# Two-layer transformer trunk with differential, sliding-window and latent attention heads

A Trainium2 kernel in Tile, and a series of changes to it. Each change is traced through the code, then its result is given.

The kernel runs two layers over 512 tokens of width 2048: pre-norm, gated attention of three kinds, output projection, post-norm and residual add. ScalarE and VectorE split the projection operands into high and low F32R parts, and `three` sums three partial products in PSUM. `stream` loads weight rows into `raw` tiles and splits them into `whi` and `wlo`; `sweep` issues the matmuls into the four `psg` banks and calls `lanes.tick()`. Each tick advances the attention generators of two lanes, which use the `psa` banks "b0" and "b1" and tagged slots of the pool `w2`. PE keeps the order of the code under `tc.manual_schedule`, while slots by tag and generated semaphores order the other engines.

## The inputs

The reference program's inputs, by name, type and shape:

~~~text
x: float32 [1, 512, 2048]
positions: int32 [1, 512]
pre_norm_w: float32 [2, 2048]
post_norm_w: float32 [2, 2048]
w_in: float32 [2, 2048, 5952]
diff_lambda_q1: float32 [2, 64]
diff_lambda_k1: float32 [2, 64]
diff_lambda_q2: float32 [2, 64]
diff_lambda_k2: float32 [2, 64]
diff_subln_w: float32 [2, 128]
sink_logits: float32 [2, 16]
mla_q_norm_w: float32 [2, 512]
mla_kv_norm_w: float32 [2, 512]
w_uq: float32 [2, 512, 768]
w_ukv: float32 [2, 512, 1024]
w_out: float32 [2, 2048, 2048]
~~~

## The kernel

This version passes the check below.

~~~python
import math
from collections import deque
from contextlib import ExitStack, nullcontext
import numpy as np
import concourse.bass as bass
import concourse.tile as tile
from concourse import mybir
from concourse.masks import make_identity
from concourse._compat import with_exitstack
F32 = mybir.dt.float32
F32R = mybir.dt.float32r
I32 = mybir.dt.int32
AF = mybir.ActivationFunctionType
ALU = mybir.AluOpType
AX = mybir.AxisListType
P = 128
S = 512
NB = S // P
DM = 2048
KT = DM // P
DEPTH = 2
NEG = -1e30
EPS = 1e-6
SUB_EPS = 1e-5
MAGIC = 12582912.0
RSQRT_SEED = 0x5F3759DF
A_Q, A_K, A_V, A_G = 0, 512, 1024, 1536
B_Q, B_K, B_G = 2048, 3072, 3328
C_Q, C_KV, C_KR, C_G = 4352, 4864, 5376, 5440
_NAMES = ["x", "positions", "pre_norm_w", "post_norm_w", "w_in", "diff_lambda_q1",
          "diff_lambda_k1", "diff_lambda_q2", "diff_lambda_k2", "diff_subln_w", "sink_logits",
          "mla_q_norm_w", "mla_kv_norm_w", "w_uq", "w_ukv", "w_out"]
def two_pi_pieces():
    from fractions import Fraction
    two_pi = Fraction("6.28318530717958647692528676655900576839433879875021")
    out, rest = [], two_pi
    for gran in (10, 23, 36):
        part = Fraction(int(rest * 2 ** gran), 2 ** gran)
        out.append(float(part))
        rest -= part
    out.append(float(rest))
    return out
class Lanes:
    def __init__(self):
        self.now = 0.0
        self.queue = deque()
        self.lane = [None, None]
    def add(self, fn, *args):
        task = {"make": lambda lane: fn(lane, *args), "ready": 0.0, "until": None, "done": False}
        self.queue.append(task)
        return task
    def step(self, i):
        if self.lane[i] is None:
            if not self.queue:
                return False
            task = self.queue.popleft()
            task["gen"] = task["make"](i)
            self.lane[i] = task
        task = self.lane[i]
        if task["ready"] > self.now or (task["until"] is not None and not task["until"]()):
            return False
        task["until"] = None
        try:
            got = next(task["gen"])
        except StopIteration:
            task["done"] = True
            self.lane[i] = None
            return True
        if callable(got):
            task["until"] = got
        else:
            task["ready"] = self.now + got
        return True
    def tick(self):
        for i in range(2):
            self.step(i)
    def finish(self, *tasks):
        while not all(t["done"] for t in tasks):
            if not (self.step(0) | self.step(1)):
                ready = [t["ready"] for t in self.lane if t is not None and t["ready"] > self.now]
                assert ready, "a lane waits for something that is issued later"
                self.now = min(ready)
    def finish_until(self, cond):
        while not cond():
            if not (self.step(0) | self.step(1)):
                ready = [t["ready"] for t in self.lane if t is not None and t["ready"] > self.now]
                assert ready, "a lane waits for something that is issued later"
                self.now = min(ready)
@with_exitstack
def trunk(ctx: ExitStack, tc: tile.TileContext, ins, inv_freq, out):
    nc = tc.nc
    PS = bass.MemoryType.PSUM
    const = ctx.enter_context(tc.tile_pool(name="const", bufs=1))
    w2 = ctx.enter_context(tc.tile_pool(name="w2", bufs=1))
    wraw = ctx.enter_context(tc.tile_pool(name="wraw", bufs=N_RAW))
    wsp = ctx.enter_context(tc.tile_pool(name="wsp", bufs=N_SPLIT))
    small = ctx.enter_context(tc.tile_pool(name="small", bufs=12))
    layer_c = ctx.enter_context(tc.tile_pool(name="layer_c", bufs=1))
    psg = ctx.enter_context(tc.tile_pool(name="psg", bufs=4, space=PS))
    psa = ctx.enter_context(tc.tile_pool(name="psa", bufs=2, space=PS))
    dram = ctx.enter_context(tc.tile_pool(name="dram", bufs=1, space=bass.MemoryType.DRAM))
    def slot(name, tag, dt=F32, shape=(P, S)):
        return w2.tile(list(shape), dt, name=name, tag=tag, bufs=SLOTS[tag])
    def bank(name, lane):
        return psa.tile([P, S], F32, name=name, tag=f"b{lane}")
    def sm(name, n=4, dt=F32):
        return small.tile([P, n], dt, name=name, tag=f"sm{n}")
    lanes = Lanes()
    V = nc.vector
    A = nc.scalar
    def mm(out_, a, b, start, stop):
        lanes.now += max(0.107, 0.417e-3 * math.prod(b.shape[1:]))
        nc.tensor.matmul(out_, a, b, start=start, stop=stop, skip_group_check=True)
    def transpose(out_, in_):
        lanes.now += 0.107
        nc.tensor.transpose(out_, in_, ident)
    def split(hi, lo, src, scale=None):
        if scale is None:
            A.copy(hi, src)
            V.tensor_tensor(lo, src, hi.bitcast(F32), op=ALU.subtract)
        else:
            A.activation(hi, src, AF.Copy, scale=scale)
            V.scalar_tensor_tensor(lo, src, scale, hi.bitcast(F32), op0=ALU.mult, op1=ALU.subtract)
    def rsqrt(x, name, n=4):
        y, u = sm(name, n), sm("rsq_u", n)
        V.tensor_scalar(u.bitcast(I32), x.bitcast(I32), 1, None, op0=ALU.arith_shift_right)
        V.tensor_scalar(y.bitcast(I32), u.bitcast(I32), -1, RSQRT_SEED, op0=ALU.mult, op1=ALU.add)
        for _ in range(3):
            V.tensor_tensor(u, y, y, op=ALU.mult)
            V.scalar_tensor_tensor(u, u, -0.5, x, op0=ALU.mult, op1=ALU.mult)
            V.scalar_tensor_tensor(y, u, 1.5, y, op0=ALU.add, op1=ALU.mult)
        return y
    ident = const.tile([P, P], F32, name="ident")
    make_identity(nc, ident)
    act_hi = const.tile([P, 2, KT, 256], F32R, name="act_hi")
    act_lo = const.tile([P, 2, KT, 256], F32R, name="act_lo")
    ones_r = const.tile([P, P], F32R, name="ones_r")
    ones_f = const.tile([P, 2], F32, name="ones_f")
    nc.gpsimd.memset(ones_f, 1.0)
    A.activation(ones_r, ident, AF.Copy, scale=0.0, bias=1.0)
    causal = const.tile([P, S], F32, name="causal")
    nc.gpsimd.memset(causal, 0.0)
    nc.gpsimd.affine_select(out=causal[:, 384:512], in_=causal[:, 384:512], pattern=[[-1, P]],
                            compare_op=ALU.is_ge, fill=NEG, base=0, channel_multiplier=1)
    band = const.tile([P, 256], F32, name="band")
    nc.gpsimd.memset(band, 0.0)
    nc.gpsimd.affine_select(out=band[:, 0:128], in_=band[:, 0:128], pattern=[[1, P]],
                            compare_op=ALU.is_gt, fill=NEG, base=0, channel_multiplier=-1)
    nc.gpsimd.affine_select(out=band[:, 128:256], in_=band[:, 128:256], pattern=[[-1, P]],
                            compare_op=ALU.is_ge, fill=NEG, base=0, channel_multiplier=1)
    x_mid = dram.tile([S, DM], F32, name="x_mid")
    y_spill = [dram.tile([P, 8, S], F32, name=f"y_spill{l}") for l in range(DEPTH)]
    tabs = [const.tile([P, NB, 64], F32, name=n) for n in ("cos_k", "sin_k", "cos_q", "sin_q")]
    def rope_tables():
        cos_k, sin_k, cos_q, sin_q = tabs
        pos_i = sm("pos_i", NB, I32)
        nc.gpsimd.dma_start(out=pos_i, in_=ins["positions"].rearrange("b (m p) -> p (b m)", p=P))
        pos = sm("pos", NB)
        V.tensor_copy(pos, pos_i)
        freq = slot("freq", "et", shape=(P, 32))
        nc.gpsimd.dma_start(out=freq, in_=inv_freq.partition_broadcast(P))
        H = 32 * NB
        ang, r, t = (slot(n, "gy", shape=(P, H)) for n in ("ang", "red", "tmp"))
        for m in range(NB):
            V.tensor_scalar(ang[:, 32 * m:32 * m + 32], freq, pos[:, m:m + 1], None, op0=ALU.mult)
        pc = two_pi_pieces()
        ks = []
        V.tensor_copy(r, ang)
        for e in (22, 11, 0):
            k = slot("k", "gy", shape=(P, H))
            V.tensor_scalar(t, r, 1.0 / (2 * math.pi * 2.0 ** e), MAGIC, op0=ALU.mult, op1=ALU.add)
            V.tensor_scalar(k, t, -MAGIC, None, op0=ALU.add)
            if e:
                for j in range(3):
                    V.scalar_tensor_tensor(r, k, -pc[j] * 2.0 ** e, r, op0=ALU.mult, op1=ALU.add)
            ks.append(k)
        V.tensor_copy(r, ang)
        for lev, j in ((0, 0), (1, 0), (0, 1), (2, 0), (1, 1), (0, 2), (2, 1), (1, 2), (0, 3), (2, 2)):
            V.scalar_tensor_tensor(r, ks[lev], -pc[j] * 2.0 ** (22, 11, 0)[lev], r,
                                   op0=ALU.mult, op1=ALU.add)
        V.tensor_scalar(t, r, 1.0 / (2 * math.pi), MAGIC, op0=ALU.mult, op1=ALU.add)
        V.tensor_scalar(t, t, -MAGIC, None, op0=ALU.add)
        for j in range(3):
            V.scalar_tensor_tensor(r, t, -pc[j], r, op0=ALU.mult, op1=ALU.add)
        lim = 3.1415925
        V.tensor_scalar(r, r, lim, -lim, op0=ALU.min, op1=ALU.max)
        V.tensor_scalar(t, r, -1.0, None, op0=ALU.mult)
        V.tensor_tensor(t, t, r, op=ALU.max)
        V.tensor_scalar(t, t, -1.0, math.pi / 2, op0=ALU.mult, op1=ALU.add)
        rv, tv = (z.rearrange("p (m f) -> p m f", f=32) for z in (r, t))
        A.activation(cos_k[:, :, 0:32], tv, AF.Sin)
        A.activation(sin_k[:, :, 32:64], rv, AF.Sin)
        V.tensor_copy(cos_k[:, :, 32:64], cos_k[:, :, 0:32])
        V.tensor_scalar(sin_k[:, :, 0:32], sin_k[:, :, 32:64], -1.0, None, op0=ALU.mult)
        V.tensor_scalar(cos_q, cos_k, 0.125, None, op0=ALU.mult)
        V.tensor_scalar(sin_q, sin_k, 0.125, None, op0=ALU.mult)
    def rope(dst, src, m, heads, scaled, dup=False):
        co, si = (tabs[2], tabs[3]) if scaled else (tabs[0], tabs[1])
        n = heads * 64
        t = slot("rope", "et")[:, 0:n]
        sv = src.rearrange("p (h d) -> p h d", d=64)
        tv = t.rearrange("p (h d) -> p h d", d=64)
        V.tensor_tensor(tv[:, :, 0:32], sv[:, :, 32:64],
                        si[:, m:m + 1, 0:32].broadcast_to([P, heads, 32]), op=ALU.mult)
        V.tensor_tensor(tv[:, :, 32:64], sv[:, :, 0:32],
                        si[:, m:m + 1, 32:64].broadcast_to([P, heads, 32]), op=ALU.mult)
        V.tensor_tensor(sv, sv, co[:, m:m + 1, :].broadcast_to([P, heads, 64]), op=ALU.mult)
        if dup:
            dv = dst.rearrange("p (h u d) -> p h u d", u=2, d=64)
            V.tensor_tensor(dv[:, :, 0, :], sv, tv, op=ALU.add)
            V.tensor_tensor(dv[:, :, 1, :], sv, tv, op=ALU.add)
        else:
            V.tensor_tensor(dst, src, t, op=ALU.add)
    ahead = [False]
    def stream(w, segs, nk, C, rows=0):
        for k0 in range(0, nk, 2):
            raw = wraw.tile([P, 2, S], F32, name="raw", tag="raw")
            c = 0
            for off, width in segs:
                nc.sync.dma_start(
                    out=raw[:, :, c:c + width],
                    in_=w[rows + k0 * P:rows + (k0 + 2) * P, off:off + width].rearrange("(k p) c -> p k c", p=P))
                c += width
            for i in range(2):
                hi = wsp.tile([P, S], F32R, name="whi", tag="whi")[:, 0:C]
                lo = wsp.tile([P, S], F32R, name="wlo", tag="wlo")[:, 0:C]
                with (tc.high_priority() if ahead[0] else nullcontext()):
                    split(hi, lo, raw[:, i, 0:C])
                yield k0 + i, hi, lo
    def three(out_ap, a, b, first, last):
        (ah, al), (bh, bl) = a, b
        mm(out_ap, ah, bh, start=first, stop=False)
        mm(out_ap, ah, bl, start=False, stop=False)
        mm(out_ap, al, bh, start=False, stop=last)
    def sweep(tiles, nk, jobs, after=None):
        def run(group):
            for job in jobs:
                for n, t in group:
                    job(t, n == 0, n == nk - 1)
            for n, t in group:
                if after:
                    after(n)
            lanes.tick()
        held = []
        for n, t in enumerate(tiles):
            held.append((n, t))
            if n in (0, nk - 2):
                continue
            run(held)
            held = []
    def act(k):
        return act_hi[:, :, k, :], act_lo[:, :, k, :]
    def act_block(k, m):
        c = slice((m % 2) * P, (m % 2) * P + P)
        return act_hi[:, m // 2, k, c], act_lo[:, m // 2, k, c]
    def cut(pair, j, n=P):
        return pair[0][:, j * n:(j + 1) * n], pair[1][:, j * n:(j + 1) * n]
    def gbanks(n):
        return [psg.tile([P, S], F32, name="g", tag="g") for _ in range(n)]
    def gemm_tok(block, w, segs, C, nk=KT, ms=range(NB), kruns=None, before=None, after=None):
        ps = gbanks(len(ms))
        def tiles():
            for k0, cnt in kruns or ((0, nk),):
                for k, hi, lo in stream(w, segs, cnt, C, k0 * P):
                    if before:
                        before(k0 + k)
                    yield k0 + k, hi, lo
        sweep(tiles(), nk, [lambda t, a, z, p=p, m=m: three(p[:, 0:C], block(t[0], m), t[1:], a, z)
                            for p, m in zip(ps, ms)], after)
        return ps
    def gemm_T(rows, w, segs, nk=KT):
        ps = gbanks(4)
        sweep(stream(w, segs, nk, S), nk,
              [lambda t, a, z, p=p, j=j: three(p, cut(t[1:], j), rows(t[0]), a, z) for j, p in enumerate(ps)])
        return ps
    def silu(ps, gate):
        t = slot("tanh", "et")
        A.activation(t, ps, AF.Tanh, scale=0.5)
        V.scalar_tensor_tensor(gate, t, 1.0, ps, op0=ALU.add, op1=ALU.mult)
    def stack_q(lane, tag, tok_tiles, c0):
        t = bank("qT", lane)
        for m in range(NB):
            transpose(t[:, m * P:(m + 1) * P], tok_tiles[m][:, c0:c0 + P])
        e, o = slot("qe", tag, F32R), slot("qo", tag, F32R)
        A.copy(e[0:64], t[0:64])
        A.copy(o[64:128], t[64:128])
        V.tensor_tensor(e[64:128], t[0:64], e[0:64].bitcast(F32), op=ALU.subtract)
        V.tensor_tensor(o[0:64], t[64:128], o[64:128].bitcast(F32), op=ALU.subtract)
        return e, o
    def dup_k(lane, tok_tiles, c0, tag="k"):
        t = bank("kT", lane)
        for m in range(NB):
            transpose(t[:, m * P:(m + 1) * P], tok_tiles[m][:, c0:c0 + P])
        hi, lo = slot("kh", tag, F32R), slot("kl", tag, F32R)
        split(hi, lo, t)
        return hi, lo
    def prob_slots(lane):
        a, b, d = (slot("p", f"p{lane}") for _ in range(3))
        return [a[:, 0:128], b[:, 0:256], a[:, 128:512], d]
    def causal_AV(lane, probs, v):
        def turn(js):
            t = bank("pT", lane)
            base = 0
            for j in js:
                for i in range(j, NB):
                    transpose(t[:, base + (i - j) * P:base + (i - j + 1) * P], probs[i][:, j * P:(j + 1) * P])
                base += (NB - j) * P
            hi, lo = slot("pTh", f"pT{lane}", F32R), slot("pTl", f"pT{lane}", F32R)
            split(hi[:, 0:base], lo[:, 0:base], t[:, 0:base])
            return hi, lo
        def use(js, pair):
            base = 0
            for j in js:
                n = (NB - j) * P
                c = slice(base, base + n)
                three(o[:, j * P:S], v(j), (pair[0][:, c], pair[1][:, c]), j == 0, j == 2)
                base += n
        last = turn((0,))
        yield L_SPLIT
        o = bank("oT", lane)
        for prev, js in (((0,), (1, 3)), ((1, 3), (2,))):
            use(prev, last)
            last = turn(js)
            yield L_SPLIT
        use((2,), last)
        return o
    def softmax_rows(p, scores, n, mask, scale=None):
        mx, nm, den, rec = (sm(z, 1) for z in ("mx", "nm", "den", "rec"))
        V.tensor_tensor_reduce(p, scores, mask, 1.0, -3e38, op0=ALU.add, op1=ALU.max, accum_out=mx)
        if scale is None:
            V.tensor_scalar(nm, mx, -1.0, None, op0=ALU.mult)
            A.activation(p, p, AF.Exp, bias=nm, accum_out=den)
        else:
            V.tensor_scalar(nm, mx, scale, -1.0, op0=ALU.mult, op1=ALU.mult)
            A.activation(p, p, AF.Exp, bias=nm, scale=scale, accum_out=den)
        V.reciprocal(rec, den)
        return rec
    def col_sums(t, sq):
        for m in range(NB):
            mm(t[:, 2 * m:2 * m + 2], sq[:, m * P:(m + 1) * P], ones_f, start=m == 0, stop=m == NB - 1)
        return t[:, 0:2 * NB].rearrange("p (m u) -> p m u", u=2)[:, :, 0]
    def diagonals(r, tag):
        rh, rl = sm("rh", NB, F32R), sm("rl", NB)
        V.tensor_copy(rh, r)
        V.tensor_tensor(rl, r, rh.bitcast(F32), op=ALU.subtract)
        dh, dl = slot("dh", tag, F32R), slot("dl", tag, F32R)
        eye = ident.rearrange("p (o k) -> p o k", o=1).broadcast_to([P, NB, P])
        for d, z in ((dh, rh.bitcast(F32)), (dl, rl)):
            V.tensor_tensor(d.rearrange("p (m k) -> p m k", k=P), eye,
                            z.rearrange("p (m o) -> p m o", o=1).broadcast_to([P, NB, P]), op=ALU.mult)
        return dh, dl
    def spread(t, diag):
        mm(t, ones_r, diag[0], start=True, stop=False)
        mm(t, ones_r, diag[1], start=False, stop=True)
    def layer_constants(l):
        c = {}
        for n, name, w in (("qnw", "mla_q_norm_w", 4), ("kvnw", "mla_kv_norm_w", 4)):
            c[n] = layer_c.tile([P, w], F32, name=f"{n}{l}")
            nc.gpsimd.dma_start(out=c[n], in_=ins[name][l].rearrange("(k p) -> p k", p=P))
        lam_init = 0.8 - 0.6 * math.exp(-0.3 * l)
        sub = layer_c.tile([P, 1], F32, name=f"sub{l}")
        nc.gpsimd.dma_start(out=sub, in_=ins["diff_subln_w"][l].rearrange("(p o) -> p o", o=1))
        V.tensor_scalar(sub, sub, 0.5 * (1.0 - lam_init), None, op0=ALU.mult)
        sink = layer_c.tile([P, 16], F32, name=f"sink{l}")
        nsink = layer_c.tile([P, 16], F32, name=f"nsink{l}")
        nc.gpsimd.dma_start(out=sink, in_=ins["sink_logits"][l].partition_broadcast(P))
        V.tensor_scalar(nsink, sink, -1.0, None, op0=ALU.mult)
        lt = slot("lam_in", "et", shape=(P, 4, 64))
        for i, n in enumerate(("q1", "k1", "q2", "k2")):
            nc.gpsimd.dma_start(out=lt[:, i, :], in_=ins["diff_lambda_" + n][l].partition_broadcast(P))
        d, junk = sm("lam_d", 2), slot("lam_j", "et", shape=(P, 64))
        for i in range(2):
            V.tensor_tensor(junk, lt[:, 2 * i, :], lt[:, 2 * i + 1, :], op=ALU.mult)
            V.tensor_reduce(d[:, i:i + 1], junk, axis=AX.X, op=ALU.add)
        A.activation(d, d, AF.Exp)
        nlam = layer_c.tile([P, 1], F32, name=f"nlam{l}")
        V.tensor_tensor(nlam, d[:, 1:2], d[:, 0:1], op=ALU.subtract)
        V.tensor_scalar(nlam, nlam, -lam_init, None, op0=ALU.add)
        c.update(sub=sub, sink=sink, nsink=nsink, nlam=nlam)
        return c
    def row_scale(ssp):
        ss = sm("ss", 1)
        V.tensor_reduce(ss, ssp, axis=AX.X, op=ALU.add)
        V.tensor_scalar(ss, ss, 1.0 / DM, EPS, op0=ALU.mult, op1=ALU.add)
        return rsqrt(ss, "r", 1)
    def pre_norm(lane, m, xs, prew):
        ssp = sm("ssp")
        for n in range(4):
            sq = slot("sq", f"pT{lane}")
            A.activation(sq, xs[n], AF.Square, accum_out=ssp[:, n:n + 1])
        r = row_scale(ssp)
        h = []
        for n in range(4):
            h.append(slot("h", f"p{lane}"))
            V.scalar_tensor_tensor(h[n], xs[n], r, prew[n], op0=ALU.mult, op1=ALU.mult)
        yield L_NORM
        c = slice((m % 2) * P, (m % 2) * P + P)
        for n in range(4):
            t = bank("hT", lane)
            for j in range(4):
                transpose(t[:, j * P:(j + 1) * P], h[n][:, j * P:(j + 1) * P])
            split(act_hi[:, m // 2, 4 * n:4 * n + 4, c], act_lo[:, m // 2, 4 * n:4 * n + 4, c],
                  t.rearrange("p (k x) -> p k x", x=P))
            if n == 1:
                yield L_ROWS
        yield L_SPLIT
    def norm_rows(name, l, *tags):
        rows = []
        for n in range(4):
            rows.append(slot(name, tags[n % len(tags)]))
            nc.gpsimd.dma_start(out=rows[n], in_=ins[name][l, n * S:(n + 1) * S].partition_broadcast(P))
        return rows
    def layer(l, c, norms):
        w_in, w_out, w_uq, w_ukv = (ins[n][l] for n in ("w_in", "w_out", "w_uq", "w_ukv"))
        gates = [None] * KT
        def gate_chunk(col, first):
            for j, ps in enumerate(gemm_T(act, w_in, [(col, S)])):
                gates[first + j] = slot("gate", "gy")
                silu(ps, gates[first + j])
        kr = (slot("kh", "kr", F32R), slot("kl", "kr", F32R))
        kb = [(slot("kh", "k", F32R), slot("kl", "k", F32R)) for _ in range(2)]
        vb = [(slot("vbh", "v", F32R, (P, NB, 2, 64)), slot("vbl", "v", F32R, (P, NB, 2, 64))) for _ in range(2)]
        def key_half(lane, half, kd):
            for pair in ((0, 1), (2,)):
                t = bank("kT", lane)
                for u, a in enumerate(pair):
                    for m in range(2):
                        transpose(t[:, 256 * u + m * P:256 * u + (m + 1) * P], kd[m][:, a * P:(a + 1) * P])
                for u, a in enumerate(pair):
                    hi, lo = (kr, kb[0], kb[1])[a]
                    cc = slice(256 * half, 256 * half + 256)
                    split(hi[:, cc], lo[:, cc], t[:, 256 * u:256 * u + 256])
            yield L_SPLIT
        def rotate_q(ps, m):
            t, d = slot("q_raw", "raw"), slot("q_rot", "rot")
            A.copy(t, ps)
            rope(d, t, m, 8, True)
            return d
        qt = [[None] * NB for _ in range(2)]
        keys = []
        for half in range(2):
            ms = (2 * half, 2 * half + 1)
            lanes.finish(*norms[half])
            ps = gemm_tok(act_block, w_in, [(C_KR, 64), (B_K, 256)], 320, ms=ms)
            lanes.finish(*keys)
            kd = []
            for t_ps, m in zip(ps, ms):
                t, d = slot("kv_raw", "raw"), slot("kd", "rot")
                A.copy(t[:, 0:320], t_ps[:, 0:320])
                rope(d[:, 0:384], t[:, 0:192], m, 3, False, dup=True)
                kd.append(d)
                for g in range(2):
                    tv = t[:, 192 + 64 * g:256 + 64 * g].rearrange("p (o d) -> p o d", o=1).broadcast_to([P, 2, 64])
                    split(vb[g][0][:, m], vb[g][1][:, m], tv)
            keys.append(lanes.add(key_half, half, kd))
            ps = gemm_tok(act_block, w_in, [(B_Q, 512)], 512, ms=ms)
            lanes.finish(*keys)
            for t_ps, m in zip(ps, ms):
                qt[0][m] = rotate_q(t_ps, m)
        def sw_scores(lane, g, h, q):
            pt = [slot("p", f"p{lane}", shape=(P, 2, 256)) for _ in range(2)]
            mx, nm, es, den = (sm(z) for z in ("mx", "nm", "es", "den"))
            blocks = []
            for i0 in (0, 2):
                t = bank("sc", lane)
                for i in (i0, i0 + 1):
                    k0 = max(i - 1, 0) * P
                    c0, c1 = 256 * (i - i0) + (P if i == 0 else 0), 256 * (i - i0) + 256
                    cc = slice(i * P, (i + 1) * P)
                    mm(t[:, c0:c1], q[:, cc], kb[g][0][:, k0:(i + 1) * P], start=True, stop=False)
                    mm(t[:, c0:c1], q[:, cc], kb[g][1][:, k0:(i + 1) * P], start=False, stop=True)
                for i in (i0, i0 + 1):
                    b0 = P if i == 0 else 0
                    p = pt[i0 // 2][:, i - i0, b0:256]
                    V.tensor_tensor_reduce(p, t[:, 256 * (i - i0) + b0:256 * (i - i0) + 256], band[:, b0:256],
                                           1.0, -3e38, op0=ALU.add, op1=ALU.max, accum_out=mx[:, i:i + 1])
                    blocks.append(p)
            V.tensor_scalar(nm, mx, -1.0, c["nsink"][:, h:h + 1], op0=ALU.mult, op1=ALU.min)
            A.activation(es, nm, AF.Exp, bias=c["sink"][:, h:h + 1])
            for i in range(NB):
                A.activation(blocks[i], blocks[i], AF.Exp, bias=nm[:, i:i + 1], accum_out=den[:, i:i + 1])
            V.tensor_tensor(den, den, es, op=ALU.add)
            V.reciprocal(den, den)
            for i in range(NB):
                V.tensor_scalar(blocks[i], blocks[i], den[:, i:i + 1], None, op0=ALU.mult)
            return pt
        def sw_pair(lane, g, pr):
            qq = stack_q(lane, f"qE{lane}", qt[g], 128 * pr)
            yield L_SPLIT
            pts = []
            for u in range(2):
                pts.append(sw_scores(lane, g, 8 * g + 2 * pr + u, qq[u]))
                yield L_ROWS
            yield L_SW
            def turn(u, js):
                t = bank("pT", lane)
                base = 0
                for j in js:
                    for i in range(j, min(j + 2, NB)):
                        off = 128 if i == j else 0
                        transpose(t[:, base:base + P], pts[u][i // 2][:, i % 2, off:off + P])
                        base += P
                hi, lo = slot("pTh", f"pT{lane}", F32R), slot("pTl", f"pT{lane}", F32R)
                split(hi[:, 0:base], lo[:, 0:base], t[:, 0:base])
                return hi, lo
            def use(o, js, pair):
                base = 0
                for j in js:
                    n = (min(j + 2, NB) - j) * P
                    cc = slice(base, base + n)
                    three(o[:, j * P:j * P + n], tuple(z[:, j].rearrange("p u d -> p (u d)") for z in vb[g]),
                          (pair[0][:, cc], pair[1][:, cc]), j == 0, j == 3)
                    base += n
            k = 4 + 4 * g + pr
            for u in range(2):
                last = turn(u, (0, 2))
                yield L_SPLIT
                o = bank("oT", lane)
                use(o, (0, 2), last)
                last = turn(u, (1, 3))
                yield L_SPLIT
                use(o, (1, 3), last)
                yield lambda: gates[k] is not None
                ro = slice(64 * u, 64 * u + 64)
                V.scalar_tensor_tensor(gates[k][ro], o[ro], 0.5, gates[k][ro], op0=ALU.mult, op1=ALU.mult)
            nc.gpsimd.dma_start(out=y_spill[l][:, k - 4, :], in_=gates[k])
        ahead[0] = True
        pairs = [[lanes.add(sw_pair, 0, pr) for pr in range(4)]]
        gate_chunk(B_G, 4)
        gate_chunk(B_G + 512, 8)
        ps = gemm_tok(act_block, w_in, [(B_Q + 512, 512)], 512)
        lanes.finish(*pairs[0])
        for m in range(NB):
            qt[1][m] = rotate_q(ps[m], m)
        pairs.append([lanes.add(sw_pair, 1, pr) for pr in range(4)])
        def latent(ps, norm_w):
            hi, lo, ssum = [], [], slot("ssum", "et")
            for j in range(4):
                hi.append(slot("ch", "gy", F32R))
                lo.append(slot("cl", "gy", F32R))
                sq = ssum if j == 0 else slot("sq", "et")
                A.activation(sq, ps[j], AF.Square)
                split(hi[j], lo[j], ps[j], norm_w[:, j:j + 1])
                if j:
                    V.tensor_tensor(ssum, ssum, sq, op=ALU.add)
            return hi, lo, ssum
        def latent_scale(lane, ssum, factor, out_):
            ms = sm("ms")
            V.tensor_scalar(ms, col_sums(bank("css", lane), ssum), 1.0 / 512, EPS, op0=ALU.mult, op1=ALU.add)
            V.tensor_scalar(out_, rsqrt(ms, "rlat"), factor, None, op0=ALU.mult)
            yield L_RSQRT
        qscale = layer_c.tile([P, NB], F32, name=f"qscale{l}")
        kvscale = layer_c.tile([P, NB], F32, name=f"kvscale{l}")
        R = slot("R", "R")
        def kv_scale(lane, ssum):
            yield L_SPLIT
            yield from latent_scale(lane, ssum, 1.0, kvscale)
            d = diagonals(kvscale, f"pT{lane}")
            yield L_SPLIT
            t = bank("R", lane)
            spread(t, d)
            A.copy(R, t)
        def q_scale(lane, ssum):
            yield L_SPLIT
            yield from latent_scale(lane, ssum, 192.0 ** -0.5, qscale)
        ps = gemm_T(act, w_in, [(C_Q, S)])
        qh, ql, ssum = latent(ps, c["qnw"])
        scales = [lanes.add(q_scale, ssum)]
        ps = gemm_T(act, w_in, [(C_KV, S)])
        lanes.finish(*pairs[1], *scales)
        kvh, kvl, ssum = latent(ps, c["kvnw"])
        scales.append(lanes.add(kv_scale, ssum))
        ps = gemm_tok(lambda k, m: cut((qh[k], ql[k]), m), w_uq, [(192 * h + 128, 64) for h in range(4)], 256, nk=4)
        qr = []
        for m in range(NB):
            t, d = slot("qr_raw", "raw"), slot("qr", "rot")
            A.copy(t[:, 0:256], ps[m][:, 0:256])
            rope(d[:, 0:256], t[:, 0:256], m, 4, False)
            qr.append(d)
        qrs = [None] * 4
        def rotary_q(lane, pr):
            yield L_SPLIT
            qrs[2 * pr:2 * pr + 2] = stack_q(lane, f"qE{pr}", qr, 128 * pr)
            yield L_SPLIT
        stacks = [lanes.add(rotary_q, pr) for pr in range(2)]
        qn = []
        for ps in gemm_T(lambda k: (qh[k], ql[k]), w_uq, [(192 * h, 128) for h in range(4)], nk=4):
            t = (slot("qnh", "gy", F32R), slot("qnl", "gy", F32R))
            split(t[0], t[1], ps)
            qn.append(t)
        def up_kv(pr, ready):
            ps = gbanks(4)
            def key_job(t, a, z, j):
                k, hi, lo = t
                three(ps[j], cut((hi, lo), 2 * j), (kvh[k], kvl[k]), a, z)
            def value_job(t, a, z, u):
                k, hi, lo = t
                hv, lv = (x.rearrange("p (h x) -> p h x", x=256)[:, :, 128:256] for x in (hi, lo))
                for m in (2 * u, 2 * u + 1):
                    three(ps[2 + u][:, (m % 2) * 256:(m % 2) * 256 + 256], cut((kvh[k], kvl[k]), m), (hv, lv),
                          a and m % 2 == 0, z and m % 2 == 1)
            sweep(stream(w_ukv, [(512 * pr, 512)], 4, 512), 4,
                  [lambda t, a, z, j=j: key_job(t, a, z, j) for j in range(2)]
                  + [lambda t, a, z, u=u: value_job(t, a, z, u) for u in range(2)])
            lanes.finish(*ready)
            kn = []
            vv = [(slot("vh", "v", F32R, (P, 2, 256)), slot("vl", "v", F32R, (P, 2, 256))) for _ in range(2)]
            for j in range(2):
                t = (slot("knh", "k", F32R), slot("knl", "k", F32R))
                kf = slot("kf", "et")
                V.tensor_tensor(kf, ps[j], R, op=ALU.mult)
                split(t[0], t[1], kf)
                kn.append(t)
            for m in range(NB):
                split(vv[m // 2][0][:, m % 2, :], vv[m // 2][1][:, m % 2, :],
                      ps[2 + m // 2][:, (m % 2) * 256:(m % 2) * 256 + 256], kvscale[:, m:m + 1])
            return kn, vv
        def mla_head(lane, h, kn, vv):
            j = h % 2
            yield L_SPLIT
            probs = prob_slots(lane)
            for i in range(NB):
                t = bank("sc", lane)
                n = (i + 1) * P
                cc = slice(i * P, (i + 1) * P)
                three(t[:, 0:n], cut(qn[h], i), (kn[j][0][:, 0:n], kn[j][1][:, 0:n]), True, False)
                mm(t[:, 0:n], qrs[h][:, cc], kr[0][:, 0:n], start=False, stop=False)
                mm(t[:, 0:n], qrs[h][:, cc], kr[1][:, 0:n], start=False, stop=True)
                rec = softmax_rows(probs[i], t[:, 0:n], n, causal[:, S - n:S], qscale[:, i:i + 1])
                V.tensor_scalar(probs[i], probs[i], rec, None, op0=ALU.mult)
                if i == 1:
                    yield L_ROWS
            yield L_MLA
            o = yield from causal_AV(lane, probs, lambda b: cut(tuple(z[:, b % 2, :] for z in vv[b // 2]), j))
            yield lambda: gates[12 + h] is not None
            V.scalar_tensor_tensor(gates[12 + h], o, 0.5, gates[12 + h], op0=ALU.mult, op1=ALU.mult)
        kn, vv = up_kv(0, scales + stacks)
        heads = [lanes.add(mla_head, h, kn, vv) for h in (0, 1)]
        gate_chunk(C_G, 12)
        kn, vv = up_kv(1, heads)
        heads = [lanes.add(mla_head, h, kn, vv) for h in (2, 3)]
        gate_chunk(A_G, 0)
        for k in range(4, 12):
            gates[k] = slot("yb", "gy")
            nc.gpsimd.dma_start(out=gates[k], in_=y_spill[l][:, k - 4, :])
        stage = [0] * 5
        def da_head(lane, h, rot, vv):
            yield L_SPLIT
            yield lambda: h == 0 or stage[h - 1] >= 2
            qq = stack_q(lane, f"qE{lane}", rot, 256)
            kk = [dup_k(lane, rot, 0)]
            yield L_SPLIT
            kk.append(dup_k(lane, rot, 128))
            stage[h] = 1
            yield L_SPLIT
            probs = prob_slots(lane)
            for i in range(NB):
                n = (i + 1) * P
                cc = slice(i * P, (i + 1) * P)
                p1 = slot("p", f"p{lane}")[:, 0:n]
                recs = []
                for u in range(2):
                    t = bank("sc", lane)
                    mm(t[:, 0:n], qq[u][:, cc], kk[u][0][:, 0:n], start=True, stop=False)
                    mm(t[:, 0:n], qq[u][:, cc], kk[u][1][:, 0:n], start=False, stop=True)
                    recs.append(softmax_rows((probs[i], p1)[u], t[:, 0:n], n, causal[:, S - n:S]))
                V.tensor_tensor(recs[1], recs[1], c["nlam"], op=ALU.mult)
                V.tensor_scalar(probs[i], probs[i], recs[0], None, op0=ALU.mult)
                V.scalar_tensor_tensor(probs[i], p1, recs[1], probs[i], op0=ALU.mult, op1=ALU.add)
                if i < 3:
                    yield L_ROWS
            stage[h] = 2
            yield L_DA
            o = yield from causal_AV(lane, probs, lambda b: (vv[0][:, b, :], vv[1][:, b, :]))
            sq, on = slot("sq", f"p{lane}"), slot("on", f"p{lane}")
            A.activation(sq, o, AF.Square)
            V.scalar_tensor_tensor(on, o, c["sub"], gates[h], op0=ALU.mult, op1=ALU.mult)
            yield L_ROWS
            ms = sm("ms")
            V.tensor_scalar(ms, col_sums(bank("css", lane), sq), 1.0 / 128, SUB_EPS, op0=ALU.mult, op1=ALU.add)
            d = diagonals(rsqrt(ms, "rsub"), f"pT{lane}")
            yield L_RSQRT + L_SPLIT
            t = bank("R", lane)
            spread(t, d)
            V.tensor_tensor(gates[h], on, t, op=ALU.mult)
        das = []
        def split_y(k):
            split(act_hi[:, :, k, :], act_lo[:, :, k, :], gates[k].rearrange("p (h t) -> p h t", h=2))
        for h in range(4):
            last = h == 3
            ps = gemm_tok(
                act_block, w_in, [(A_K + 128 * h, 128), (A_Q + 128 * h, 128), (A_V + 128 * h, 128)], 384,
                after=(lambda k: split_y(k) if k >= 4 else None) if last else None)
            if h == 0:
                lanes.finish(*heads)
            if h > 0:
                lanes.finish_until(lambda: stage[h - 1] >= 1)
            if h > 1:
                lanes.finish(das[h - 2])
            rot = []
            vv = (slot("vh", "v", F32R, (P, NB, P)), slot("vl", "v", F32R, (P, NB, P)))
            for m in range(NB):
                t, d = slot("da_raw", "raw"), slot("da_rot", "rot")
                A.copy(t[:, 0:384], ps[m][:, 0:384])
                rope(d[:, 0:256], t[:, 0:128], m, 2, False, dup=True)
                rope(d[:, 256:384], t[:, 128:256], m, 2, True)
                rot.append(d)
                split(vv[0][:, m, :], vv[1][:, m, :], t[:, 256:384])
            das.append(lanes.add(da_head, h, rot, vv))
        final = l + 1 == DEPTH
        post, pre = [], []
        ssp = [sm("ssp") for _ in range(NB)]
        ob = [[None] * 4 for _ in range(NB)]
        def late_y(k):
            if k == 0:
                lanes.finish(*das)
                for j in range(4):
                    split_y(j)
                post.extend(norm_rows("post_norm_w", l, "k"))
                if not final:
                    pre.extend(norm_rows("pre_norm_w", l + 1, "qE0", "qE1"))
        def out_chunk(n, ms):
            ps = gemm_tok(act_block, w_out, [(n * S, S)], S, ms=ms, kruns=((4, 12), (0, 4)),
                          before=late_y if n == 0 else None)
            for t, m in zip(ps, ms):
                sq = slot("sq", "et")
                A.activation(sq, t, AF.Square, accum_out=ssp[m][:, n:n + 1])
                ob[m][n] = slot("ob", "gy")
                V.tensor_tensor(ob[m][n], t, post[n], op=ALU.mult)
        def finish(lane, m):
            src, dst = (ins["x"][0] if l == 0 else x_mid), (out[0] if final else x_mid)
            r = row_scale(ssp[m])
            for n in range(4):
                here = (slice(m * P, (m + 1) * P), slice(n * S, (n + 1) * S))
                xo = slot("xo", f"p{lane}")
                nc.sync.dma_start(out=xo, in_=src[here])
                V.scalar_tensor_tensor(ob[m][n], ob[m][n], r, xo, op0=ALU.mult, op1=ALU.add)
                nc.sync.dma_start(out=dst[here], in_=ob[m][n])
            if not final:
                yield from pre_norm(lane, m, ob[m], pre)
        for n in range(3):
            out_chunk(n, range(NB))
        norms = []
        for half in range(2):
            ms = (2 * half, 2 * half + 1)
            out_chunk(3, ms)
            ahead[0] = False
            norms.append([lanes.add(finish, m) for m in ms])
        if final:
            lanes.finish(*norms[0], *norms[1])
        return norms
    xs = []
    for m in range(NB):
        xs.append([])
        for n in range(4):
            t = slot("x0", "gy")
            nc.sync.dma_start(out=t, in_=ins["x"][0, m * P:(m + 1) * P, n * S:(n + 1) * S])
            xs[m].append(t)
    pre = norm_rows("pre_norm_w", 0, "qE0", "qE1")
    norms = [[lanes.add(pre_norm, m, xs[m], pre) for m in (2 * half, 2 * half + 1)] for half in range(2)]
    lanes.finish(*norms[0])
    rope_tables()
    for l in range(DEPTH):
        norms = layer(l, layer_constants(l), norms)
SLOTS = {"gy": 20, "kr": 2, "p0": 4, "p1": 4, "pT0": 2, "pT1": 2, "qE0": 2, "qE1": 2, "k": 4, "v": 4,
         "rot": 4, "raw": 3, "et": 3, "R": 1}
N_RAW = 2
N_SPLIT = 3
L_SPLIT = 2.6
L_ROWS = 2.2
L_SW = 5.0
L_MLA = 4.0
L_DA = 4.5
L_NORM = 6.0
L_RSQRT = 3.0
def kernel(**inputs):
    import concourse.bacc as bacc
    from concourse.bass_utils import run_bass_kernel_spmd
    nc = bacc.Bacc("TRN2", target_bir_lowering=False, num_devices=1)
    arrays, aps = {}, {}
    for name in _NAMES:
        a = np.ascontiguousarray(np.asarray(inputs[name]))
        arrays[name] = a
        aps[name] = nc.dram_tensor(name, a.shape, mybir.dt.from_np(a.dtype), kind="ExternalInput").ap()
    freq = np.power(10000.0, -np.arange(0, 64, 2) / 64.0).astype(np.float32)
    arrays["inv_freq"] = freq
    inv = nc.dram_tensor("inv_freq", freq.shape, F32, kind="ExternalInput").ap()
    out = nc.dram_tensor("out", (1, S, DM), F32, kind="ExternalOutput").ap()
    with tile.TileContext(nc) as tc:
        with tc.manual_schedule(engines={mybir.EngineType.PE}):
            trunk(tc, aps, inv, out)
    r = run_bass_kernel_spmd(nc, [arrays], core_ids=[0])
    return r.results[0]["out"]
~~~

## The check

Each version is built for the chip and then run in the instruction-level simulator with its race detector on. The run must end, and the outputs must be finite and agree with the reference within bounds. A version can fail by a data race (a PSUM bank conflict among them), a semaphore race, a deadlock, NaN or inf, wrong values, a read of memory that it has not written, or a refusal by the build. The simulator fills memory that was never written with NaN and refuses most reads of bytes that still belong to an earlier tile. Tile gives a tile its slot at its first write; tiles of one tag take their slots in the order in which the code first writes them, while other ready work may be reordered; a deadlock over slots is found when the kernel is built.

## Change 1, to the kernel above

~~~diff
--- before.py
+++ after.py
@@ -756,15 +756,15 @@
             t = slot("x0", "gy")
             nc.sync.dma_start(out=t, in_=ins["x"][0, m * P:(m + 1) * P, n * S:(n + 1) * S])
             xs[m].append(t)
-    pre = norm_rows("pre_norm_w", 0, "qE0", "qE1")
+    pre = norm_rows("pre_norm_w", 0, "qE")
     norms = [[lanes.add(pre_norm, m, xs[m], pre) for m in (2 * half, 2 * half + 1)] for half in range(2)]
     lanes.finish(*norms[0])
     rope_tables()
     for l in range(DEPTH):
         norms = layer(l, layer_constants(l), norms)
-SLOTS = {"gy": 20, "kr": 2, "p0": 4, "p1": 4, "pT0": 2, "pT1": 2, "qE0": 2, "qE1": 2, "k": 4, "v": 4,
+SLOTS = {"gy": 20, "kr": 2, "p0": 4, "p1": 4, "pT0": 2, "pT1": 2, "qE0": 2, "qE1": 2, "qE": 4, "k": 4, "v": 4,
          "rot": 4, "raw": 3, "et": 3, "R": 1}
-N_RAW = 2
+N_RAW = 3
 N_SPLIT = 3
 L_SPLIT = 2.6
 L_ROWS = 2.2
~~~

The change loads the first layer's `pre` rows under a new four-slot tag "qE" instead of "qE0" and "qE1", and raises `N_RAW` from 2 to 3. Two things are to be checked: whether the four rows under "qE" each keep their slot until the last `pre_norm` has read them, and whether all pools together still fit in an SBUF partition.

`norm_rows` with the single tag "qE" puts all four rows under it, and `SLOTS["qE"]` is 4, so each row has a slot. `stack_q` names only "qE0" and "qE1", so no other tile asks for "qE". The rows stay until the last `pre_norm` has read `prew[n]`.

Each tag of `w2` holds 2 KiB tiles. The old entries sum to 57 slots, 114 KiB; the four "qE" slots make it 122 KiB. A `raw` tile is [128, 2, 512] in fp32, 4 KiB, so three take 12 KiB. The pool `const` holds 64 KiB in `act_hi` and `act_lo`, 4 in `tabs`, 2 in `causal`, 1 in `band`, and 0.5 each in `ident` and `ones_r`: 72 KiB before `ones_f`.

The Trainium skill's SBUF page leaves about 208 KiB per partition after the descriptor scratch. `const`, `w2` and `wraw` come to 206 KiB. `wsp` needs 2 tags of 3 tiles of 2 KiB, 12 KiB, and about 2 remain, so its allocation cannot be placed.

Verdict: the build refuses it.

Result: the version was refused by the build.

~~~text
ValueError: Not enough space for pool "wsp" with 12 kb per partition, max_allocated=0 in MemoryType.SB. There was 1.8125 kb per partition left
  Pool allocated at kernel.py:96
  line 791, in kernel: trunk(tc, aps, inv, out)
~~~

## Change 2, to the kernel above

~~~diff
--- before.py
+++ after.py
@@ -1,6 +1,6 @@
 import math
 from collections import deque
-from contextlib import ExitStack, nullcontext
+from contextlib import ExitStack
 import numpy as np
 import concourse.bass as bass
 import concourse.tile as tile
@@ -211,7 +211,6 @@
             V.tensor_tensor(dv[:, :, 1, :], sv, tv, op=ALU.add)
         else:
             V.tensor_tensor(dst, src, t, op=ALU.add)
-    ahead = [False]
     def stream(w, segs, nk, C, rows=0):
         for k0 in range(0, nk, 2):
             raw = wraw.tile([P, 2, S], F32, name="raw", tag="raw")
@@ -224,8 +223,7 @@
             for i in range(2):
                 hi = wsp.tile([P, S], F32R, name="whi", tag="whi")[:, 0:C]
                 lo = wsp.tile([P, S], F32R, name="wlo", tag="wlo")[:, 0:C]
-                with (tc.high_priority() if ahead[0] else nullcontext()):
-                    split(hi, lo, raw[:, i, 0:C])
+                split(hi, lo, raw[:, i, 0:C])
                 yield k0 + i, hi, lo
     def three(out_ap, a, b, first, last):
         (ah, al), (bh, bl) = a, b
@@ -524,7 +522,6 @@
                 ro = slice(64 * u, 64 * u + 64)
                 V.scalar_tensor_tensor(gates[k][ro], o[ro], 0.5, gates[k][ro], op0=ALU.mult, op1=ALU.mult)
             nc.gpsimd.dma_start(out=y_spill[l][:, k - 4, :], in_=gates[k])
-        ahead[0] = True
         pairs = [[lanes.add(sw_pair, 0, pr) for pr in range(4)]]
         gate_chunk(B_G, 4)
         gate_chunk(B_G + 512, 8)
@@ -744,7 +741,6 @@
         for half in range(2):
             ms = (2 * half, 2 * half + 1)
             out_chunk(3, ms)
-            ahead[0] = False
             norms.append([lanes.add(finish, m) for m in ms])
         if final:
             lanes.finish(*norms[0], *norms[1])
~~~

The change removes the `ahead` flag and the `tc.high_priority()` context, so every `split` in `stream` is issued at ordinary priority. Two things are to be checked: whether the `whi` and `wlo` slots still turn over without a cyclic wait against the fixed PE order, and whether no use of `ahead` or `nullcontext` is left in the code.

`sweep` holds a tile back only at `if n in (0, nk - 2):`, so at most two `whi` and two `wlo` tiles stand with matmuls not yet issued, and each tag has 3 slots. When `stream` writes a fourth tile, every matmul of the first is already earlier in the code. Those matmuls need their own split, an activation block and a `psg` bank whose last readers are earlier still, since each caller consumes `ps` before the next projection.

Lane matmuls between them in the PE order use the banks "b0" and "b1" and slots of `w2`, never `wsp`. Priority ranks ready instructions; it creates no tile, read or first write. Every wait for a `whi` or `wlo` slot therefore points backward in the code, and no ring closes.

`ahead` stood at its definition, the `with` line and two assignments in `layer`; `nullcontext` stood in the import and the `with` line. The diff removes all of these and keeps `ExitStack`, which `trunk` uses. No name is left unbound.

Verdict: it passes the check.

Result: the version passed the check.

## Change 3, to the kernel above

~~~diff
--- before.py
+++ after.py
@@ -524,7 +524,6 @@
                 ro = slice(64 * u, 64 * u + 64)
                 V.scalar_tensor_tensor(gates[k][ro], o[ro], 0.5, gates[k][ro], op0=ALU.mult, op1=ALU.mult)
             nc.gpsimd.dma_start(out=y_spill[l][:, k - 4, :], in_=gates[k])
-        ahead[0] = True
         pairs = [[lanes.add(sw_pair, 0, pr) for pr in range(4)]]
         gate_chunk(B_G, 4)
         gate_chunk(B_G + 512, 8)
~~~

The change deletes `ahead[0] = True`, so `stream` always enters `nullcontext()` and its `split` calls run at ordinary priority throughout. Two things are to be checked: whether the remaining uses of `ahead` stay valid with the flag always false, and whether the weight splits and the lane work can share the engines and slots without a cyclic wait against the fixed PE order.

`ahead = [False]` still defines the list, and the only reader is `with (tc.high_priority() if ahead[0] else nullcontext()):`. With the flag never raised, that expression yields `nullcontext()`, which is still imported. `ahead[0] = False` near the end of `layer` stores the value already there. All three uses stay valid.

The weight path owns `wraw`, `wsp` and the four `psg` banks; the lanes own two banks each of "b0" and "b1", 8 banks in all. They meet on PE, ACT and DVE, and on SP, where `finish` queues its DMAs beside the `raw` loads. `stream` issues both splits of a `raw` tile before the next load, and `sweep` leaves at most 2 of the 3 `whi` slots with unissued matmuls, so the slot of a new `whi` waits only for instructions earlier in the code.

The lane instructions ahead of those matmuls on PE wait for instructions also issued earlier. Where `sw_pair` or `mla_head` needs a gate, a yield such as `yield lambda: gates[k] is not None` delays its lines until `silu` has been issued. Ordinary priority only changes the choice among ready instructions, so waits keep pointing backward and none is cyclic.

Verdict: it passes the check.

Result: the version passed the check.

## Change 4, on top of change 2

~~~diff
--- before.py
+++ after.py
@@ -758,9 +758,9 @@
     rope_tables()
     for l in range(DEPTH):
         norms = layer(l, layer_constants(l), norms)
-SLOTS = {"gy": 20, "kr": 2, "p0": 4, "p1": 4, "pT0": 2, "pT1": 2, "qE0": 2, "qE1": 2, "k": 4, "v": 4,
+SLOTS = {"gy": 20, "kr": 2, "p0": 4, "p1": 4, "pT0": 2, "pT1": 2, "qE0": 2, "qE1": 2, "qE": 4, "k": 4, "v": 4,
          "rot": 4, "raw": 3, "et": 3, "R": 1}
-N_RAW = 2
+N_RAW = 3
 N_SPLIT = 3
 L_SPLIT = 2.6
 L_ROWS = 2.2
~~~

The change adds a four-slot entry "qE" to `SLOTS`, with no `slot` call naming that tag, and raises `N_RAW` from 2 to 3. Two things are to be checked: whether all pools together still fit in an SBUF partition with a third `raw` buffer, and whether the `raw` loads in `stream` stay ordered against the `split` reads when three buffers rotate.

`slot` passes `bufs=SLOTS[tag]` only for a tag that some call names. The calls name "qE0" and "qE1", through `f"qE{lane}"`, `f"qE{pr}"` and `norm_rows`; none names "qE", so the new entry reserves nothing. `w2` stays at 57 slots of 2 KiB, 114 KiB. `const` holds 64 KiB in `act_hi` and `act_lo` and 8 KiB in `tabs`, `causal`, `band`, `ident` and `ones_r`, 72 KiB before `ones_f`. A `raw` tile of [128, 2, 512] in fp32 is 4 KiB, so `wraw` grows from 8 to 12 KiB.

That is 198 KiB when `wsp` is placed. It needs `whi` and `wlo`, 3 tiles of 2 KiB each, 12 KiB. The sum is 210 KiB, and the Trainium skill's SBUF page gives about 208 KiB usable per partition.

The rotation itself is ordered: each `raw` is written by `nc.sync.dma_start` and read by two `split` calls, and a fourth tile waits for both splits of the first. The arithmetic decides: `wsp` finds less than 10 KiB and cannot be placed.

Verdict: the build refuses it.

Result: the version was refused by the build.

~~~text
ValueError: Not enough space for pool "wsp" with 12 kb per partition, max_allocated=0 in MemoryType.SB. There was 9.8125 kb per partition left
  Pool allocated at kernel.py:96
  line 787, in kernel: trunk(tc, aps, inv, out)
~~~

## Change 5, to the kernel above

~~~diff
--- before.py
+++ after.py
@@ -224,8 +224,7 @@
             for i in range(2):
                 hi = wsp.tile([P, S], F32R, name="whi", tag="whi")[:, 0:C]
                 lo = wsp.tile([P, S], F32R, name="wlo", tag="wlo")[:, 0:C]
-                with (tc.high_priority() if ahead[0] else nullcontext()):
-                    split(hi, lo, raw[:, i, 0:C])
+                split(hi, lo, raw[:, i, 0:C])
                 yield k0 + i, hi, lo
     def three(out_ap, a, b, first, last):
         (ah, al), (bh, bl) = a, b
~~~

The change calls `split` in `stream` directly, without the conditional `tc.high_priority()`, and leaves the `ahead` assignments and the `nullcontext` import in place. Two things are to be checked: whether each `whi` and `wlo` tile is still written before its matmuls and freed without a cyclic wait against lane work, and whether the remaining `ahead` assignments have no effect on the instructions built.

In `stream`, `split` writes `hi` by `A.copy(hi, src)` and `lo` by a subtraction that reads `hi`; only then does `yield k0 + i, hi, lo` hand the pair to `sweep`, whose jobs issue the matmuls. The tracked write-to-read dependence makes each matmul wait for its split at any priority.

`sweep` defers the tiles n = 0 and n = nk - 2 and runs each with its successor, so at most two pairs are unread in code order against `N_SPLIT = 3` slots per tag. A pair's slots are freed by matmuls already issued. Lane work standing before those matmuls on PE draws on `psa` and `w2`, which `stream` never uses, and its inputs are issued earlier in turn. No wait points forward, so no ring forms.

After the edit nothing reads `ahead`. `ahead = [False]`, `ahead[0] = True` and `ahead[0] = False` are Python list operations that issue no instruction, and the list remains defined in `trunk` for `layer` to store into. The unused import of `nullcontext` issues nothing either.

Verdict: it passes the check.

Result: the version passed the check.

## Change 6, on top of change 2

~~~diff
--- before.py
+++ after.py
@@ -705,7 +705,8 @@
                 split(vv[0][:, m, :], vv[1][:, m, :], t[:, 256:384])
             das.append(lanes.add(da_head, h, rot, vv))
         final = l + 1 == DEPTH
-        post, pre = [], []
+        post = norm_rows("post_norm_w", l, "k")
+        pre = None if final else norm_rows("pre_norm_w", l + 1, "qE0", "qE1")
         ssp = [sm("ssp") for _ in range(NB)]
         ob = [[None] * 4 for _ in range(NB)]
         def late_y(k):
~~~

The change moves the first `post` and `pre` norm-row loads ahead of the output projection, while `late_y` keeps its own `extend` calls. Two things are to be checked: whether the rows loaded in `late_y` can obtain slots beside the earlier ones, and whether the last `da_head` can obtain its "k" slots and its lane's "qE0" or "qE1" slots before any work that depends on its result.

In layer 0 `final` is false, so `pre` becomes four rows: 0 and 2 fill both "qE0" slots, 1 and 3 fill both "qE1" slots. The four `post` rows fill all 4 "k" slots. `late_y` at `k == 0` appends four more to each list. `prew[n]` and `post[n]` use n below 4, so nothing reads the appended rows; they stand behind the first rows until those are released.

Head 3 comes after the first rows too, because `lanes.add` has issued none of its lines. Its `stack_q` finds its lane's "qE0" or "qE1" full, and its `dup_k` finds "k" full. The `qT` tile and the first `kT` keep both `psa` banks of the lane, so PE, fixed in code order, stops at the second `dup_k`.

Behind that point lie the `w_out` matmuls for k = 0 to 3, and those for k = 3 read the split of `gates[3]`, which head 3 has yet to finish. Their sum feeds `ob`, whose multiply releases `post` and whose `pre_norm` releases `pre`. Rows, head 3, matmuls and `ob` wait in a closed circle.

Verdict: it deadlocks.

Result: the version deadlocked.

~~~text
DeadlockException: Deadlock detected!
Tile pre_norm_w_8008 (needed by I-8009, InstDMACopy from kernel.py::409) is waiting for a slot of tag 'qE0' of pool 'w2' (bufs=2); all of that tag's slots are held by pre_norm_w_7504, pre_norm_w_7508.
Tile qe_7659 (needed by I-7661, InstTensorCopy from kernel.py::283) is waiting for a slot of tag 'qE1' of pool 'w2' (bufs=2); all of that tag's slots are held by pre_norm_w_7506, pre_norm_w_7510.
Tile kh_7670 (needed by I-7672, InstTensorCopy from kernel.py::119) is waiting for a slot of tag 'k' of pool 'w2' (bufs=4); all of that tag's slots are held by post_norm_w_7496, post_norm_w_7498, post_norm_w_7500, post_norm_w_7502.
Tile kT_7712 (needed by I-7713, InstMatmult from kernel.py::116) is waiting for a slot of tag 'b1' of pool 'psa' (bufs=2); all of that tag's slots are held by kT_7665, qT_7654.
[cut]
~~~
